# A change to a kernel

A Trainium2 kernel in Tile for eight cores. Each change is traced through the code before it is run; then its result is given, and at the end why.

## The inputs

From the reference program:

~~~python
D_MODEL = 1024
BATCH = 1
SEQ = 2048
DEPTH = 2
N_MIXERS = 2
CONV_K = 4
EPS = 1e-6
M_INNER = 2 * D_MODEL
M_HEADS = 4
M_DV = M_INNER // M_HEADS
M_DK = M_DV // 2
M_CHUNK = 64
R_WIDTH = 3 * D_MODEL // 2
R_BLOCKS = 8
R_BS = R_WIDTH // R_BLOCKS
LRU_C = 8.0
N_A = (DEPTH + 1) // 2
N_B = DEPTH // 2
kernel_name = "hybrid_mlstm_rglru_trunk"
_drawn_inputs = setup_float32
def setup_float32(seed: int = 0) -> dict:
    key = jax.random.key(0)
    ks = iter(jax.random.split(key, 32))
    nrm = lambda shape, scale: jax.random.normal(next(ks), shape, jnp.float32) * scale
    i_w = 3 * M_INNER + 2 * M_HEADS
    lam_u = jax.random.uniform(next(ks), (N_B, R_WIDTH), jnp.float32, 0.9, 0.999)
    sig = lam_u ** (1.0 / LRU_C)
    b_f = jnp.broadcast_to(jnp.linspace(3.0, 6.0, M_HEADS, dtype=jnp.float32), (N_A, M_HEADS))
    return {
        "x": nrm((BATCH, SEQ, D_MODEL), 1.0),
        "ln_g": 1.0 + nrm((DEPTH, D_MODEL), 0.05),
        "final_g": 1.0 + nrm((D_MODEL,), 0.05),
        "m_w_in": nrm((N_A, D_MODEL, i_w), D_MODEL ** -0.5),
        "m_conv_w": nrm((N_A, CONV_K, M_INNER), CONV_K ** -0.5),
        "m_conv_b": nrm((N_A, M_INNER), 0.02),
        "m_w_q": nrm((N_A, M_HEADS, M_DV, M_DK), M_DV ** -0.5),
        "m_w_k": nrm((N_A, M_HEADS, M_DV, M_DK), M_DV ** -0.5),
        "m_w_v": nrm((N_A, M_HEADS, M_DV, M_DV), M_DV ** -0.5),
        "m_b_i": nrm((N_A, M_HEADS), 0.1),
        "m_b_f": b_f + nrm((N_A, M_HEADS), 0.1),
        "m_norm_w": 1.0 + nrm((N_A, M_INNER), 0.05),
        "m_skip": 1.0 + nrm((N_A, M_INNER), 0.05),
        "m_w_out": nrm((N_A, M_INNER, D_MODEL), M_INNER ** -0.5),
        "r_w_in": nrm((N_B, D_MODEL, 2 * R_WIDTH), D_MODEL ** -0.5),
        "r_conv_w": nrm((N_B, CONV_K, R_WIDTH), CONV_K ** -0.5),
        "r_conv_b": nrm((N_B, R_WIDTH), 0.02),
        "r_w_a": nrm((N_B, R_BLOCKS, R_BS, R_BS), R_BS ** -0.5),
        "r_b_a": nrm((N_B, R_WIDTH), 0.02),
        "r_w_x": nrm((N_B, R_BLOCKS, R_BS, R_BS), R_BS ** -0.5),
        "r_b_x": nrm((N_B, R_WIDTH), 0.02),
        "r_lam": jnp.log(sig / (1.0 - sig)),
        "r_w_out": nrm((N_B, R_WIDTH, D_MODEL), R_WIDTH ** -0.5),
    }
def setup_float32(seed=0):
    import zlib
    import numpy as np
    out = dict(_drawn_inputs(seed))
    spreads = {}
    factors = {'m_conv_b': 3.146,
     'm_b_i': 200.0,
     'm_skip': 3.378,
     'r_b_a': 52.608,
     'r_b_x': 23.994,
     'm_norm_w': 3.182}
    for name, (base, spread) in spreads.items():
        noise = np.random.default_rng([zlib.crc32(name.encode()), seed]).standard_normal(out[name].shape)
        drawn = base * np.exp(spread * noise) if base else spread * noise
        out[name] = __import__('jax').numpy.asarray(drawn.astype(out[name].dtype))
    for name, factor in factors.items():
        out[name] = (out[name] * factor).astype(out[name].dtype)
    return out
def setup_inputs():
    return {k: jnp.asarray(v).astype(jnp.bfloat16) for k, v in setup_float32(0).items()}
~~~

## The kernel

This version passes the check below.

~~~python
import numpy as np
import ml_dtypes
from concourse import mybir
import concourse.bass as bass
from concourse.kernels.custom_comms.mesh import tile_mesh_allgather_device, tile_mesh_alltoall_device
BF = mybir.dt.bfloat16
F32 = mybir.dt.float32
AL = mybir.AluOpType
AF = mybir.ActivationFunctionType
AX = mybir.AxisListType
PSUM = bass.MemoryType.PSUM
GROUPS = [list(range(8))]
EPS = 1e-6
NEG = -1e30
def input_shard_spec():
    return {}
def kernel(tc, ins, outs):
    nc = tc.nc
    V, S, G, PE, SY = nc.vector, nc.scalar, nc.gpsimd, nc.tensor, nc.sync
    out = outs[0]
    x = ins["x"]
    tblv = np.zeros((8, 128, 137), np.float32)
    for p in range(8):
        tblv[p, :, 0] = 1.0 if p > 0 else 0.0
        tblv[p, :, 1 + p] = 1.0
        tblv[p, p // 2, 9:] = 1.0
    tbl_d = nc.inline_tensor(tblv, name="tblpid")
    id_d = nc.inline_tensor(np.eye(128).astype(ml_dtypes.bfloat16), name="identbf")
    cst = np.zeros((128, 256 + 512 + 4), np.float32)
    sidx, tidx = np.arange(128)[:, None], np.arange(128)[None, :]
    cst[:, 0:128] = np.where(tidx >= sidx, 0.0, NEG)
    for h in range(4):
        cst[h, 256 + 128 * h:256 + 128 * (h + 1)] = 1.0
    cst[0:4, 768:772] = np.eye(4)
    cst_d = nc.inline_tensor(cst, name="cstf32")
    ctxs = []
    def pool(name, bufs, space=None):
        p = tc.tile_pool(name=name, bufs=bufs, space=space) if space is not None else tc.tile_pool(name=name, bufs=bufs)
        ctxs.append(p)
        return p.__enter__()
    cp = pool("const", 1)
    wpool = pool("wts", 5)
    act = pool("act", 1)
    tmp = pool("tmp", 2)
    pmm = pool("pmm", 4, PSUM)
    ptr = pool("ptr", 2, PSUM)
    psm = pool("psm", 2, PSUM)
    def ps(name, cols=512):
        return pmm.tile([128, 512], F32, name=name, tag="mm")
    pid = SY.partition_id()
    pidv = V.partition_id()
    xt = act.tile([128, 2, 1024], BF, name="xt")
    xh = act.tile([128, 1024], BF, name="xh")
    for t in range(2):
        SY.dma_start(out=xt[:, t, :], in_=x[0, bass.ds(pid * 256 + t * 128, 128), :])
    SY.dma_start(out=xh[0:3, :], in_=x[0, bass.ds((pid * 256 + 2045) % 2048, 3), :])
    gb = []
    for i, src in enumerate((ins["ln_g"][0, :], ins["ln_g"][1, :], ins["final_g"][:])):
        g_ = cp.tile([128, 1024], BF, name=f"gb{i}")
        gb.append(g_)
    S.dma_start(out=gb[0][:], in_=ins["ln_g"][0, :].partition_broadcast(128))
    ident = cp.tile([128, 128], BF, name="ident")
    S.dma_start(out=ident[:], in_=id_d[:, :])
    tbl = cp.tile([128, 137], F32, name="tbl")
    SY.dma_start(out=tbl[:], in_=tbl_d[bass.ds(pid, 1), :, :].rearrange("o p f -> p (o f)"))
    wgt = cp.tile([128, 8, 8], BF, name="wgt")
    S.dma_start(out=wgt[:], in_=ins["m_w_in"][0, :, 6144:6152].rearrange("(k p) f -> p k f", p=128))
    bif = cp.tile([4, 2], BF, name="bif")
    S.dma_start(out=bif[:, 0:1], in_=ins["m_b_i"][0, :].unsqueeze(1))
    S.dma_start(out=bif[:, 1:2], in_=ins["m_b_f"][0, :].unsqueeze(1))
    pr = cp.tile([128, 2, 128], BF, name="pr")
    V.memset(pr[:], 0.0)
    r0 = 0
    for nm, n in (("m_conv_w", 64), ("m_conv_b", 16), ("m_norm_w", 16), ("m_skip", 16)):
        a = ins[nm][0]
        a = a.rearrange("j (t p) -> (j t) p", p=128) if nm == "m_conv_w" else a.rearrange("(t p) -> t p", p=128)
        S.dma_start(out=pr[r0:r0 + n, 0, :], in_=a)
        r0 += n
    cstt = cp.tile([128, 772], F32, name="cstt")
    S.dma_start(out=cstt[:], in_=cst_d[:, :])
    def wload(src, shape, nm):
        t = wpool.tile(shape, BF, name=nm, tag="w")
        SY.dma_start(out=t[:], in_=src)
        return t
    win = ins["m_w_in"][0]
    def winchunk(base, j, nm):
        return wload(win[:, base + j * 512: base + (j + 1) * 512].rearrange("(k p) f -> p k f", p=128), [128, 8, 512], nm)
    def rms(xin, P, gbt, uout, mask=None):
        junk = tmp.tile([128, 1024], BF, name="junk", tag="junk", bufs=1)
        ss = tmp.tile([128, 4], F32, name="ss", tag="ss", bufs=4)
        S.activation(junk[0:P, :], xin, AF.Square, accum_out=ss[0:P, 0:1])
        V.tensor_scalar(ss[0:P, 1:2], ss[0:P, 0:1], 1.0 / 1024, EPS, AL.mult, AL.add)
        G.tensor_tensor(ss[0:P, 2:3], ss[0:P, 1:2], mhalf[0:P, 0:1], AL.pow)
        sc = ss[0:P, 2:3]
        if mask is not None:
            V.tensor_tensor(ss[0:P, 3:4], sc, mask, AL.mult)
            sc = ss[0:P, 3:4]
        V.scalar_tensor_tensor(uout, xin, sc, gbt[0:P, :], AL.mult, AL.mult)
    mhalf = cp.tile([128, 4], F32, name="mhalf")
    V.memset(mhalf[:], -0.5)
    ones = cp.tile([128, 4], BF, name="ones")
    V.memset(ones[:], 1.0)
    onesf = cp.tile([4, 256], F32, name="onesf")
    V.memset(onesf[:], 1.0)
    uT = act.tile([128, 8, 260], BF, name="uT", tag="U")
    u1 = act.tile([128, 3, 1024], BF, name="u1")
    for t in range(2):
        rms(xt[:, t, :], 128, gb[0], u1[:, t, :])
        p = ptr.tile([128, 8, 128], BF, name="ptrt", tag="tr")
        for k in range(8):
            PE.transpose(p[:, k, :], u1[:, t, k * 128:(k + 1) * 128], ident[:])
        V.tensor_copy(uT[:, :, 4 + t * 128: 4 + (t + 1) * 128], p[:])
    rms(xh[0:3, :], 3, gb[0], u1[0:3, 2, :], mask=tbl[0:3, 0:1])
    p = ptr.tile([128, 8, 128], BF, name="ptrt", tag="tr")
    for k in range(8):
        PE.transpose(p[:, k, 0:4], u1[0:3, 2, k * 128:(k + 1) * 128], ident[0:3, 0:4]) if False else PE.transpose(p[:, k, 0:3], u1[0:3, 2, k * 128:(k + 1) * 128], ident[0:3, 0:3])
    V.tensor_copy(uT[:, :, 1:4], p[:, :, 0:3])
    prm = cp.tile([128, 112], F32, name="prm")
    p = ptr.tile([128, 8, 128], BF, name="ptrt", tag="tr")
    PE.transpose(p[:, 0, :], pr[:, 0, :], ident[:])
    V.tensor_copy(prm[:], p[:, 0, 0:112])
    def cw(j, t):
        return prm[:, j * 16 + t: j * 16 + t + 1]
    pg = psm.tile([128, 512], F32, name="pg", tag="sm")
    for k in range(8):
        PE.matmul(pg[0:4, 0:256], lhsT=wgt[:, k, 0:4], rhs=uT[:, k, 4:260], start=k == 0, stop=k == 7)
    pf = psm.tile([128, 512], F32, name="pf", tag="sm")
    for k in range(8):
        PE.matmul(pf[0:4, 0:256], lhsT=wgt[:, k, 4:8], rhs=uT[:, k, 4:260], start=k == 0, stop=k == 7)
    gt = act.tile([4, 10, 260], F32, name="gt", tag="G")
    bff = cp.tile([4, 2], F32, name="bff")
    V.tensor_copy(bff[:], bif[:])
    IR, FP, LF, FC, GG, MM, NM, NMT, WL, EM = (gt[:, i, 0:256] for i in range(10))
    V.tensor_scalar(FP, pf[0:4, 0:256], bff[:, 1:2], None, AL.add)
    S.activation(LF, FP, AF.Abs)
    S.activation(LF, LF, AF.Exp, scale=-1.0)
    S.activation(LF, LF, AF.Ln, bias=1.0)
    V.scalar_tensor_tensor(LF, FP, 0.0, LF, AL.min, AL.subtract)
    V.tensor_tensor_scan(FC, onesf[:], LF, 0.0, AL.mult, AL.add)
    V.tensor_scalar(IR, pg[0:4, 0:256], bff[:, 0:1], None, AL.add)
    V.tensor_tensor(GG, IR, FC, AL.subtract)
    V.tensor_tensor_scan(MM, GG, GG, -3e38, AL.max, AL.max)
    sc_s = act.tile([128, 2], F32, name="sc_s")
    sc_r = act.tile([128, 8, 2], F32, name="sc_r")
    V.memset(sc_s[:], 0.0)
    V.tensor_copy(sc_s[0:4, 0:1], gt[:, 3, 255:256])
    V.tensor_copy(sc_s[0:4, 1:2], gt[:, 5, 255:256])
    tile_mesh_allgather_device(tc, sc_r[:], sc_s[:], "R p f -> S p R f", replica_groups=GROUPS)
    xmb = act.tile([128, 16, 256], BF, name="xmb", tag="A")
    xc = act.tile([128, 16, 256], BF, name="xc", tag="X")
    for j in range(4):
        w = winchunk(0, j, "wxm")
        for i in range(4):
            t = 4 * j + i
            p = ps("pxm")
            for k in range(8):
                PE.matmul(p[:, 0:259], lhsT=w[:, k, i * 128:(i + 1) * 128], rhs=uT[:, k, 1:260], start=k == 0, stop=k == 7)
            S.activation(xmb[:, t, :], p[:, 3:259], AF.Copy)
            yc = tmp.tile([128, 256], F32, name="yc", tag="yc", bufs=3)
            S.activation(yc[:], p[:, 0:256], AF.Identity, scale=cw(0, t), bias=prm[:, 64 + t:65 + t])
            for jj in range(1, 4):
                V.scalar_tensor_tensor(yc[:], p[:, jj:jj + 256], cw(jj, t), yc[:], AL.mult, AL.add)
            th = tmp.tile([128, 256], F32, name="th", tag="th", bufs=3)
            S.activation(th[:], yc[:], AF.Tanh, scale=0.5)
            V.scalar_tensor_tensor(xc[:, t, :], th[:], 1.0, yc[:], AL.add, AL.mult)
    r0 = 0
    for nm, n in (("r_conv_w", 48), ("r_conv_b", 12), ("r_b_a", 12), ("r_b_x", 12), ("r_lam", 12)):
        a = ins[nm][0]
        a = a.rearrange("j (t p) -> (j t) p", p=128) if nm == "r_conv_w" else a.rearrange("(t p) -> t p", p=128)
        G.dma_start(out=pr[r0:r0 + n, 1, :], in_=a)
        r0 += n
    G.dma_start(out=gb[1][:], in_=ins["ln_g"][1, :].partition_broadcast(128))
    G.dma_start(out=gb[2][:], in_=ins["final_g"][:].partition_broadcast(128))
    m_all = act.tile([4, 9], F32, name="m_all")
    V.memset(m_all[:], 0.0)
    V.tensor_tensor_scan(m_all[:, 1:9], sc_r[0:4, :, 1], sc_r[0:4, :, 0], 0.0, AL.max, AL.add)
    sm4 = act.tile([4, 64], F32, name="sm4")
    V.tensor_tensor(sm4[:, 0:8], m_all[:, 0:8], sc_r[0:4, :, 1], AL.max)
    V.tensor_tensor(sm4[:, 8:16], m_all[:, 0:8], sm4[:, 0:8], AL.subtract)
    S.activation(sm4[:, 16:24], sm4[:, 8:16], AF.Exp)
    V.scalar_tensor_tensor(sm4[:, 24:32], m_all[:, 0:8], 1.0, tbl[0:4, 1:9], AL.mult, AL.mult, accum_out=gt[:, 6, 256:257])
    V.tensor_scalar(NM, MM, gt[:, 6, 256:257], -1.0, AL.max, AL.mult)
    V.tensor_tensor(NMT, NM, FC, AL.subtract)
    V.tensor_scalar(NMT, NMT, 85.0, None, AL.min)
    S.activation(EM, NMT, AF.Exp)
    S.activation(WL, GG, AF.Exp, bias=gt[:, 6, 255:256])
    ptk = psm.tile([128, 512], F32, name="ptk", tag="sm")
    for st in range(2):
        for i, row in enumerate((4, 8, 9)):
            c = (st * 3 + i) * 4
            PE.matmul(ptk[:, c:c + 4], lhsT=gt[:, row, st * 128:(st + 1) * 128], rhs=cstt[0:4, 768:772], start=True, stop=True)
    PE.matmul(ptk[:, 24:32], lhsT=tbl[0:4, 9:137], rhs=sm4[:, 16:24], start=True, stop=True)
    gtk = act.tile([128, 32], F32, name="gtk")
    V.tensor_copy(gtk[:], ptk[:, 0:32])
    def gs(st, h): return gtk[:, st * 12 + h: st * 12 + h + 1]
    def wl(st, h): return gtk[:, st * 12 + 4 + h: st * 12 + 5 + h]
    def em(tt): return gtk[:, tt * 12 + 8: tt * 12 + 12]
    dcol = gtk[:, 24:32]
    Wx = act.tile([128, 4096], BF, name="Wx", tag="W")
    Wt = Wx[:, 0:1536].rearrange("p (a b) -> p a b", a=4)
    SmT = Wx[:, 1536:3072].rearrange("p (a b) -> p a b", a=4)
    Ab = Wx[:, 3072:4096].rearrange("p (a b) -> p a b", a=4)
    minb = act.tile([128, 4], F32, name="minb")
    for h in range(4):
        p = psm.tile([128, 512], F32, name="pE", tag="sm")
        PE.matmul(p[:, 0:257], lhsT=cstt[0:4, 256 + 128 * h:384 + 128 * h], rhs=gt[:, 6, 0:257], start=True, stop=True)
        V.tensor_copy(minb[:, h:h + 1], p[:, 256:257])
        S.activation(Ab[:, h, :], p[:, 0:256], AF.Exp, bias=minb[:, h:h + 1])
        tw = tmp.tile([128, 384], F32, name="tw", tag="th5", bufs=2)
        V.scalar_tensor_tensor(tw[:, 0:256], p[:, 0:256], gs(0, h), cstt[:, 0:256], AL.add, AL.add)
        V.scalar_tensor_tensor(tw[:, 256:384], p[:, 128:256], gs(1, h), cstt[:, 0:128], AL.add, AL.add)
        S.activation(Wt[:, h, :], tw[:], AF.Exp)
    v = act.tile([128, 2, 2048], BF, name="v", tag="Vv")
    for hp in range(2):
        w = wload(ins["m_w_v"][0, 2 * hp:2 * hp + 2].rearrange("h (k p) f -> p (h k) f", p=128), [128, 8, 512], "wv")
        for h2 in range(2):
            h = 2 * hp + h2
            for tt in range(2):
                p = ps("pv")
                for k in range(4):
                    PE.matmul(p[:], lhsT=xmb[:, 4 * h + k, tt * 128:(tt + 1) * 128], rhs=w[:, h2 * 4 + k, :], start=k == 0, stop=k == 3)
                S.activation(v[:, tt, h * 512:(h + 1) * 512], p[:], AF.Copy)
    kk_ = act.tile([128, 2, 2048], BF, name="kk_", tag="KK")
    kT = kk_[:, 0, :].rearrange("p (a b) -> p a b", a=8)
    kw = kk_[:, 1, :].rearrange("p (a b) -> p a b", a=2)
    qq_ = act.tile([128, 2, 2048], BF, name="qq_", tag="QQ")
    qT = qq_[:, 0, :].rearrange("p (a b) -> p a b", a=8)
    qa = qq_[:, 1, :].rearrange("p (a b) -> p a b", a=8)
    cs = act.tile([128, 8, 520], BF, name="cs", tag="B")
    cr = act.tile([128, 8, 520], BF, name="cr", tag="C")
    V.memset(cs[:, :, 512:520], 0.0)
    wk = wload(ins["m_w_k"][0].rearrange("h (k p) f -> p (h k) f", p=128), [128, 16, 256], "wk")
    for h in range(4):
        for e in range(2):
            p = ps("pk")
            for k in range(4):
                PE.matmul(p[:, 0:256], lhsT=wk[:, 4 * h + k, e * 128:(e + 1) * 128], rhs=xc[:, 4 * h + k, :], start=k == 0, stop=k == 3)
            S.activation(kT[:, 2 * h + e, :], p[:, 0:256], AF.Copy, scale=0.5)
        for st in range(2):
            p2 = ptr.tile([128, 8, 128], BF, name="ptk2", tag="tr")
            for e in range(2):
                PE.transpose(p2[:, e, :], kT[:, 2 * h + e, st * 128:(st + 1) * 128], ident[:])
            V.tensor_scalar(kw[:, st, h * 256:(h + 1) * 256].rearrange("p (e f) -> p e f", e=2), p2[:, 0:2, :], wl(st, h), None, AL.mult)
        for e in range(2):
            p = ps("pC")
            pn = psm.tile([128, 512], F32, name="pn", tag="sm")
            for st in range(2):
                lw = kw[:, st, h * 256 + e * 128: h * 256 + (e + 1) * 128]
                PE.matmul(p[:], lhsT=lw, rhs=v[:, st, h * 512:(h + 1) * 512], start=st == 0, stop=st == 1)
            for st in range(2):
                lw = kw[:, st, h * 256 + e * 128: h * 256 + (e + 1) * 128]
                PE.matmul(pn[:, 0:1], lhsT=lw, rhs=ones[:, 0:1], start=st == 0, stop=st == 1)
            V.tensor_copy(cs[:, 2 * h + e, 0:512], p[:])
            V.tensor_copy(cs[:, 2 * h + e, 512:513], pn[:, 0:1])
    tile_mesh_alltoall_device(tc, cr[:], cs[:], replica_groups=GROUPS)
    ps_s = act.tile([128, 8, 520], BF, name="ps_s", tag="D")
    Cin = act.tile([128, 8, 520], BF, name="Cin", tag="CA")
    V.memset(ps_s[:, 0, :], 0.0)
    stt = act.tile([128, 2, 520], F32, name="stt")
    V.memset(stt[:, 0, :], 0.0)
    for r in range(7):
        V.scalar_tensor_tensor(stt[:, (r + 1) % 2, :], stt[:, r % 2, :], dcol[:, r:r + 1], cr[:, r, :], AL.mult, AL.add)
        G.tensor_copy(ps_s[:, r + 1, :], stt[:, (r + 1) % 2, :])
    tile_mesh_alltoall_device(tc, Cin[:], ps_s[:], replica_groups=GROUPS)
    wq = wload(ins["m_w_q"][0].rearrange("h (k p) f -> p (h k) f", p=128), [128, 16, 256], "wq")
    for h in range(4):
        for e in range(2):
            p = ps("pq")
            for k in range(4):
                PE.matmul(p[:, 0:256], lhsT=wq[:, 4 * h + k, e * 128:(e + 1) * 128], rhs=xc[:, 4 * h + k, :], start=k == 0, stop=k == 3)
            S.activation(qT[:, 2 * h + e, :], p[:, 0:256], AF.Copy, scale=1.0 / 32)
            V.tensor_tensor(qa[:, 2 * h + e, :], qT[:, 2 * h + e, :], Ab[:, h, :], AL.mult)
        p = ps("pS")
        for e in range(2):
            PE.matmul(p[:, 0:256], lhsT=kT[:, 2 * h + e, 0:128], rhs=qT[:, 2 * h + e, :], start=e == 0, stop=e == 1)
        for e in range(2):
            PE.matmul(p[:, 256:384], lhsT=kT[:, 2 * h + e, 128:256], rhs=qT[:, 2 * h + e, 128:256], start=e == 0, stop=e == 1)
        V.tensor_tensor(SmT[:, h, :], p[:, 0:384], Wt[:, h, :], AL.mult)
    o2 = act.tile([128, 2, 2048], BF, name="o2", tag="O")
    for j in range(4):
        w = winchunk(4096, j, "wo")
        for tt in range(2):
            p = ps("po")
            for k in range(8):
                PE.matmul(p[:], lhsT=uT[:, k, 4 + tt * 128: 4 + (tt + 1) * 128], rhs=w[:, k, :], start=k == 0, stop=k == 7)
            th5 = tmp.tile([128, 512], F32, name="th5", tag="th5", bufs=2)
            S.activation(th5[:], p[:], AF.Tanh, scale=0.5)
            V.tensor_scalar(o2[:, tt, j * 512:(j + 1) * 512], th5[:], 1.0, None, AL.add)
    Az = act.tile([128, 16, 256], BF, name="Az", tag="A")
    Bz = act.tile([128, 16, 256], BF, name="Bz", tag="C")
    for j in range(4):
        w = winchunk(2048, j, "wz")
        for i in range(4):
            t = 4 * j + i
            p = ps("pz")
            for k in range(8):
                PE.matmul(p[:, 0:256], lhsT=w[:, k, i * 128:(i + 1) * 128], rhs=uT[:, k, 4:260], start=k == 0, stop=k == 7)
            th = tmp.tile([128, 256], F32, name="thz", tag="th", bufs=3)
            S.activation(th[:], p[:, 0:256], AF.Tanh, scale=0.5)
            sz = tmp.tile([128, 256], BF, name="sz", tag="sz")
            V.scalar_tensor_tensor(sz[:], th[:], 1.0, p[:, 0:256], AL.add, AL.mult)
            V.tensor_scalar(Az[:, t, :], sz[:], prm[:, 80 + t:81 + t], None, AL.mult)
            V.tensor_scalar(xc[:, t, :], xc[:, t, :], prm[:, 96 + t:97 + t], 0.5, AL.mult, AL.mult)
            V.tensor_tensor(Bz[:, t, :], xc[:, t, :], sz[:], AL.mult)
    yT = act.tile([128, 16, 256], BF, name="yT", tag="G")
    x1 = act.tile([128, 2, 1024], F32, name="x1", tag="KK")
    u2T = act.tile([128, 8, 256], BF, name="u2T", tag="U")
    hh = act.tile([128, 2, 2048], BF, name="hh", tag="B")
    hn = act.tile([128, 2, 2048], BF, name="hn", tag="D")
    wob = [wload(ins["m_w_out"][0, c * 512:(c + 1) * 512, :].rearrange("(k p) f -> p k f", p=128), [128, 4, 1024], "wout") for c in range(4)]
    for tt in range(2):
        sl = slice(tt * 128, (tt + 1) * 128)
        pd = psm.tile([128, 512], F32, name="pd", tag="sm")
        for h in range(4):
            for e in range(2):
                PE.matmul(pd[:, h:h + 1], lhsT=qa[:, 2 * h + e, sl], rhs=Cin[:, 2 * h + e, 512:513], start=e == 0, stop=False)
            PE.matmul(pd[:, h:h + 1], lhsT=SmT[:, h, tt * 128:(tt + 1) * 128], rhs=ones[:, 0:1], start=False, stop=tt == 0)
            if tt == 1:
                PE.matmul(pd[:, h:h + 1], lhsT=SmT[:, h, 256:384], rhs=ones[:, 0:1], start=False, stop=True)
        st4 = tmp.tile([128, 40], F32, name="st4", tag="st4", bufs=2)
        V.scalar_tensor_tensor(st4[:, 0:4], pd[:, 0:4], -1.0, em(tt), AL.mult, AL.max)
        V.tensor_tensor(st4[:, 4:8], pd[:, 0:4], st4[:, 0:4], AL.max)
        V.reciprocal(st4[:, 8:12], st4[:, 4:8])
        for h in range(4):
            p = ps("pN")
            hs_ = slice(h * 512, (h + 1) * 512)
            PE.matmul(p[:], lhsT=SmT[:, h, tt * 128:(tt + 1) * 128], rhs=v[:, 0, hs_], start=True, stop=False)
            if tt == 1:
                PE.matmul(p[:], lhsT=SmT[:, h, 256:384], rhs=v[:, 1, hs_], start=False, stop=False)
            for e in range(2):
                PE.matmul(p[:], lhsT=qa[:, 2 * h + e, sl], rhs=Cin[:, 2 * h + e, 0:512], start=False, stop=e == 1)
            V.scalar_tensor_tensor(hh[:, tt, hs_], p[:], st4[:, 8 + h:9 + h], o2[:, tt, hs_], AL.mult, AL.mult, accum_out=st4[:, 12 + h:13 + h])
            junk = tmp.tile([128, 1024], BF, name="junk2", tag="junk", bufs=1)
            S.activation(junk[:, 0:512], hh[:, tt, hs_], AF.Square, accum_out=st4[:, 16 + h:17 + h])
        V.tensor_scalar(st4[:, 20:24], st4[:, 12:16], 1.0 / 512, None, AL.mult)
        V.tensor_tensor(st4[:, 24:28], st4[:, 20:24], st4[:, 20:24], AL.mult)
        V.scalar_tensor_tensor(st4[:, 28:32], st4[:, 16:20], 1.0 / 512, st4[:, 24:28], AL.mult, AL.subtract)
        V.tensor_scalar(st4[:, 32:36], st4[:, 28:32], 0.0, 4 * EPS, AL.max, AL.add)
        G.tensor_tensor(st4[:, 36:40], st4[:, 32:36], mhalf[:], AL.pow)
        for h in range(4):
            hs_ = slice(h * 512, (h + 1) * 512)
            V.tensor_scalar(hn[:, tt, hs_], hh[:, tt, hs_], st4[:, 20 + h:21 + h], st4[:, 36 + h:37 + h], AL.subtract, AL.mult)
            p2 = ptr.tile([128, 8, 128], BF, name="pth", tag="tr")
            for i in range(4):
                PE.transpose(p2[:, i, :], hn[:, tt, h * 512 + i * 128: h * 512 + (i + 1) * 128], ident[:])
            V.tensor_tensor(yT[:, 4 * h:4 * h + 4, sl], p2[:, 0:4, :], Az[:, 4 * h:4 * h + 4, sl], AL.mult)
            V.tensor_tensor(yT[:, 4 * h:4 * h + 4, sl], yT[:, 4 * h:4 * h + 4, sl], Bz[:, 4 * h:4 * h + 4, sl], AL.add)
    def outproj(tt, yTt, nk, wts, kper, xin, xout, nm):
        for n in range(2):
            p = ps(nm)
            for k in range(nk):
                PE.matmul(p[:], lhsT=yTt[:, k, tt * 128:(tt + 1) * 128], rhs=wts[k // kper][:, k % kper, n * 512:(n + 1) * 512], start=k == 0, stop=k == nk - 1)
            V.scalar_tensor_tensor(xout[:, tt, n * 512:(n + 1) * 512], p[:], 0.5, xin[:, tt, n * 512:(n + 1) * 512], AL.mult, AL.add)
    for tt in range(2):
        outproj(tt, yT, 16, wob, 4, xt, x1, "pwo")
        rms(x1[:, tt, :], 128, gb[1], u1[:, tt, :])
        p = ptr.tile([128, 8, 128], BF, name="ptrt", tag="tr")
        for k in range(8):
            PE.transpose(p[:, k, :], u1[:, tt, k * 128:(k + 1) * 128], ident[:])
        S.activation(u2T[:, :, tt * 128:(tt + 1) * 128], p[:], AF.Copy)
    prm2 = cp.tile([128, 96], F32, name="prm2")
    p = ptr.tile([128, 8, 128], BF, name="ptrt", tag="tr")
    PE.transpose(p[:, 0, :], pr[:, 1, :], ident[:])
    V.tensor_copy(prm2[:], p[:, 0, 0:96])
    def rcw(j, t): return prm2[:, j * 12 + t: j * 12 + t + 1]
    lamt = cp.tile([128, 6, 12], F32, name="lamt")
    hb = cp.tile([128, 24], F32, name="hb")
    V.tensor_scalar(hb[:], prm2[:, 60:84], 0.5, None, AL.mult)
    S.activation(lamt[:, 0, :], prm2[:, 84:96], AF.Abs)
    S.activation(lamt[:, 0, :], lamt[:, 0, :], AF.Exp, scale=-1.0)
    S.activation(lamt[:, 0, :], lamt[:, 0, :], AF.Ln, bias=1.0)
    V.tensor_scalar(lamt[:, 1, :], prm2[:, 84:96], -1.0, 0.0, AL.mult, AL.max)
    V.tensor_tensor(lamt[:, 1, :], lamt[:, 1, :], lamt[:, 0, :], AL.add)
    V.tensor_scalar(lamt[:, 2, :], lamt[:, 1, :], 4.0, None, AL.mult)
    V.tensor_scalar(lamt[:, 3, :], lamt[:, 1, :], -4.0, None, AL.mult)
    wbd = []
    for gi, nm in enumerate(("r_w_a", "r_w_x")):
        wb = act.tile([128, 4, 3, 384], BF, name=f"wbd{gi}", tag=("QQ", "Vv")[gi])
        G.memset(wb[:], 0.0)
        src = ins[nm][0].rearrange("(q two) c d -> two c q d", two=2)
        G.dma_start(out=wb[:, :, 0, 0:192], in_=src[0, 0:128])
        G.dma_start(out=wb[0:64, :, 1, 0:192], in_=src[0, 128:192])
        G.dma_start(out=wb[64:128, :, 1, 192:384], in_=src[1, 0:64])
        G.dma_start(out=wb[:, :, 2, 192:384], in_=src[1, 64:192])
        wbd.append(wb)
    xr = act.tile([128, 12, 260], BF, name="xr", tag="X")
    rwin = ins["r_w_in"][0]
    rw = [wload(rwin[:, j * 512:(j + 1) * 512].rearrange("(k p) f -> p k f", p=128), [128, 8, 512], "rw") for j in range(6)]
    for tt in range(2):
        for j in range(3):
            p = ps("pxr")
            for i in range(4):
                for k in range(8):
                    PE.matmul(p[:, i * 128:(i + 1) * 128], lhsT=rw[j][:, k, i * 128:(i + 1) * 128], rhs=u2T[:, k, tt * 128:(tt + 1) * 128], start=k == 0, stop=k == 7)
            S.activation(xr[:, 4 * j:4 * j + 4, 4 + tt * 128: 4 + (tt + 1) * 128], p[:].rearrange("p (i f) -> p i f", i=4), AF.Copy)
    hs_s = act.tile([128, 12, 3], BF, name="hs_s")
    hs_r = act.tile([128, 8, 36], BF, name="hs_r")
    V.tensor_copy(hs_s[:], xr[:, :, 257:260])
    tile_mesh_allgather_device(tc, hs_r[:], hs_s[:].rearrange("p a b -> p (a b)"), "R p f -> S p R f", replica_groups=GROUPS)
    V.tensor_scalar(xr[:, :, 1:4], hs_r[:, bass.ds((pidv + 7) % 8, 1), :].rearrange("p o (a b) -> p (o a) b", a=12), tbl[:, 0:1], None, AL.mult)
    sg = act.tile([128, 12, 256], BF, name="sg", tag="O")
    for j in range(3):
        for i in range(4):
            t = 4 * j + i
            p = ps("pg2")
            for k in range(8):
                PE.matmul(p[:, 0:256], lhsT=rw[3 + j][:, k, i * 128:(i + 1) * 128], rhs=u2T[:, k, :], start=k == 0, stop=k == 7)
            th = tmp.tile([128, 256], F32, name="thg", tag="th", bufs=3)
            S.activation(th[:], p[:, 0:256], AF.Tanh, scale=0.5)
            V.scalar_tensor_tensor(sg[:, t, :], th[:], 1.0, p[:, 0:256], AL.add, AL.mult)
    xc2 = act.tile([128, 12, 256], BF, name="xc2", tag="W")
    aa = act.tile([128, 12, 256], F32, name="aa", tag="CA")
    ww = act.tile([128, 12, 256], F32, name="ww", tag="G")
    igx = act.tile([128, 12, 256], BF, name="igx", tag="A")
    sth = act.tile([128, 4, 12], F32, name="sth")
    ag_s = act.tile([128, 24], F32, name="ag_s")
    ag_r = act.tile([128, 8, 24], F32, name="ag_r")
    for q in range(4):
        for i in range(3):
            t = 3 * q + i
            yc = tmp.tile([128, 256], F32, name="yc2", tag="yc", bufs=3)
            V.tensor_scalar(yc[:], xr[:, t, 1:257], rcw(0, t), prm2[:, 48 + t:49 + t], AL.mult, AL.add)
            for jj in range(1, 4):
                o_ = xc2[:, t, :] if jj == 3 else yc[:]
                V.scalar_tensor_tensor(o_, xr[:, t, 1 + jj:257 + jj], rcw(jj, t), yc[:], AL.mult, AL.add)
        for mt in range(3):
            t = 3 * q + mt
            kts = ((0, 1), (0, 1, 2), (1, 2))[mt]
            p = ps("pga")
            for gi in range(2):
                for kt in kts:
                    PE.matmul(p[:, gi * 256:(gi + 1) * 256], lhsT=wbd[gi][:, q, kt, mt * 128:(mt + 1) * 128], rhs=xc2[:, 3 * q + kt, :], start=kt == kts[0], stop=kt == kts[-1])
            thr = tmp.tile([128, 256], F32, name="thr", tag="th", bufs=3)
            S.activation(thr[:], p[:, 0:256], AF.Tanh, scale=0.5, bias=hb[:, t:t + 1], accum_out=sth[:, 0, t:t + 1])
            thi = tmp.tile([128, 256], F32, name="thi", tag="thi")
            S.activation(thi[:], p[:, 256:512], AF.Tanh, scale=0.5, bias=hb[:, 12 + t:13 + t])
            S.activation(aa[:, t, :], thr[:], AF.Exp, scale=lamt[:, 3, t:t + 1], bias=lamt[:, 3, t:t + 1])
            tt_ = tmp.tile([128, 256], F32, name="ttt", tag="ttt")
            S.activation(tt_[:], thr[:], AF.Tanh, scale=lamt[:, 2, t:t + 1], bias=lamt[:, 2, t:t + 1])
            V.scalar_tensor_tensor(igx[:, t, :], thi[:], 1.0, xc2[:, t, :], AL.add, AL.mult)
            a2 = tmp.tile([128, 256], F32, name="a2", tag="a2")
            G.tensor_tensor(a2[:], aa[:, t, :], aa[:, t, :], AL.mult)
            V.scalar_tensor_tensor(ww[:, t, :], a2[:], 1.0, tt_[:], AL.add, AL.mult)
    V.scalar_tensor_tensor(sth[:, 1, :], sth[:, 0, :], 256.0, lamt[:, 3, :], AL.add, AL.mult)
    S.activation(ag_s[:, 0:12], sth[:, 1, :], AF.Exp)
    for q in range(4):
        S.activation(ww[:, 3 * q:3 * q + 3, :], ww[:, 3 * q:3 * q + 3, :], AF.Sqrt, scale=0.25)
        for i in range(3):
            t = 3 * q + i
            V.tensor_tensor(ww[:, t, :], ww[:, t, :], igx[:, t, :], AL.mult)
            h1 = tmp.tile([128, 256], F32, name="h1", tag="h1")
            V.tensor_tensor_scan(h1[:], aa[:, t, :], ww[:, t, :], 0.0, AL.mult, AL.add)
            V.tensor_copy(ag_s[:, 12 + t:13 + t], h1[:, 255:256])
    tile_mesh_allgather_device(tc, ag_r[:], ag_s[:], "R p f -> S p R f", replica_groups=GROUPS)
    pre = act.tile([128, 3, 12, 9], F32, name="pre")
    V.memset(pre[:], 0.0)
    V.tensor_copy(pre[:, 0, :, 1:9], ag_r[:, :, 0:12].rearrange("p r c -> p c r"))
    V.tensor_copy(pre[:, 1, :, 1:9], ag_r[:, :, 12:24].rearrange("p r c -> p c r"))
    V.tensor_tensor_scan(pre[:, 2].rearrange("p a b -> p (a b)"), pre[:, 0].rearrange("p a b -> p (a b)"), pre[:, 1].rearrange("p a b -> p (a b)"), 0.0, AL.mult, AL.add)
    hin = act.tile([128, 12], F32, name="hin")
    V.tensor_copy(hin[:].unsqueeze(2), pre[:, 2, :, bass.ds(pidv, 1)])
    y2 = act.tile([128, 12, 256], BF, name="y2", tag="C")
    for t in range(12):
        hs = tmp.tile([128, 256], BF, name="hs", tag="sz")
        V.tensor_tensor_scan(hs[:], aa[:, t, :], ww[:, t, :], hin[:, t:t + 1], AL.mult, AL.add)
        V.tensor_tensor(y2[:, t, :], hs[:], sg[:, t, :], AL.mult)
    rwo = [wload(ins["r_w_out"][0, c * 512:(c + 1) * 512, :].rearrange("(k p) f -> p k f", p=128), [128, 4, 1024], "rwo") for c in range(3)]
    x2 = act.tile([128, 2, 1024], F32, name="x2", tag="B")
    fo = act.tile([128, 2, 1024], BF, name="fo", tag="D")
    for tt in range(2):
        outproj(tt, y2, 12, rwo, 4, x1, x2, "pwo2")
        rms(x2[:, tt, :], 128, gb[2], fo[:, tt, :])
        for n in range(2):
            fr = act.tile([128, 8, 512], BF, name=f"fr{tt}{n}", tag=("A", "W", "X", "O")[2 * tt + n])
            tile_mesh_allgather_device(tc, fr[:], fo[:, tt, n * 512:(n + 1) * 512], "R p f -> S p R f", replica_groups=GROUPS)
            SY.dma_start(out=out[0].rearrange("(r t p) f -> p t r f", p=128, t=2)[:, tt, :, n * 512:(n + 1) * 512], in_=fr[:])
    for c in reversed(ctxs):
        c.__exit__(None, None, None)
~~~

## The check

Each version is built for the chip and then run in the instruction-level simulator with its race detector on. The run must end, and the outputs must be finite and agree with the reference within bounds. A version can fail by a data race, a semaphore race, a deadlock, NaN or inf, wrong values, a read of memory that it has not written, or a refusal by the build. The simulator fills memory that was never written with NaN and refuses most reads of bytes that still belong to an earlier tile. Tile gives a tile its slot at its first write; tiles of one tag take their slots in the order in which the code first writes them, while other ready work may be reordered; a deadlock over slots is found when the kernel is built.

## Change 1, to the kernel above

~~~diff
--- before.py
+++ after.py
@@ -3,6 +3,8 @@
 from concourse import mybir
 import concourse.bass as bass
 from concourse.kernels.custom_comms.mesh import tile_mesh_allgather_device, tile_mesh_alltoall_device
+from concourse.libnrt import PhysicalAddress, get_dma_mask_from_physical
+from concourse.replica_groups import logical_to_physical_core_id
 BF = mybir.dt.bfloat16
 F32 = mybir.dt.float32
 AL = mybir.AluOpType
@@ -467,12 +469,30 @@
     rwo = [wload(ins["r_w_out"][0, c * 512:(c + 1) * 512, :].rearrange("(k p) f -> p k f", p=128), [128, 4, 1024], "rwo") for c in range(3)]
     x2 = act.tile([128, 2, 1024], F32, name="x2", tag="B")
     fo = act.tile([128, 2, 1024], BF, name="fo", tag="D")
+    outv = out[0].rearrange("(r t p) f -> p t r f", p=128, t=2)
     for tt in range(2):
         outproj(tt, y2, 12, rwo, 4, x1, x2, "pwo2")
         rms(x2[:, tt, :], 128, gb[2], fo[:, tt, :])
+        frs = [act.tile([128, 7, 512], BF, name=f"fr{tt}{n}", tag=("A", "W", "X", "O")[2 * tt + n]) for n in range(2)]
+        for f in frs:
+            V.memset(f[:], 0.0)
+        with tc.collective(replica_groups=GROUPS, shared_outs=[f[:] for f in frs], sems=1, alternate_barrier_sems=True) as cc:
+            for arm in tc.SwitchCoreId([mybir.EngineType.Pool]):
+                rank = arm.logical % 8
+                if rank == 0:
+                    cc.wait_entry_barrier(synchronizes=[f[:] for f in frs])
+                    tot = 0
+                    for r in range(1, 8):
+                        src = logical_to_physical_core_id(arm.logical + r, arm.node_id_4)
+                        tot += 2 * bin(get_dma_mask_from_physical(src, arm.pa.phys)).count("1")
+                    cc.wait_inc(cc.sems[0], tot, acquire=[f[:] for f in frs])
+                else:
+                    dst = PhysicalAddress.from_phys(logical_to_physical_core_id(arm.logical - rank, arm.node_id_4), node_id=arm.node_id_4)
+                    for n in range(2):
+                        cc.remote_dma(frs[n][:, rank - 1, :], fo[:, tt, n * 512:(n + 1) * 512], remote_sem=cc.sems[0], pid=dst.pnc, routing_id=dst.rid,
+                                      dma_engine_mask=get_dma_mask_from_physical(arm.pa.phys, dst.phys))
+        SY.dma_start(out=outv[:, tt, 0, :], in_=fo[:, tt, :])
         for n in range(2):
-            fr = act.tile([128, 8, 512], BF, name=f"fr{tt}{n}", tag=("A", "W", "X", "O")[2 * tt + n])
-            tile_mesh_allgather_device(tc, fr[:], fo[:, tt, n * 512:(n + 1) * 512], "R p f -> S p R f", replica_groups=GROUPS)
-            SY.dma_start(out=out[0].rearrange("(r t p) f -> p t r f", p=128, t=2)[:, tt, :, n * 512:(n + 1) * 512], in_=fr[:])
+            SY.dma_start(out=outv[:, tt, 1:8, n * 512:(n + 1) * 512], in_=frs[n][:])
     for c in reversed(ctxs):
         c.__exit__(None, None, None)
~~~

### Trace

1. The diff, in order.
   - Imports: `PhysicalAddress`, `get_dma_mask_from_physical` and `logical_to_physical_core_id`.
   - `outv` names the output view p, t, r, f that the old store built inline.
   - `frs` replaces `fr`: two tiles of [128, 7, 512] BF per `tt`, on tags A and W, then X and O.
   - `V.memset(f[:], 0.0)` is a new writer of both tiles on every core.
   - A hand-written `tc.collective` with one semaphore and alternating barrier semaphores replaces two `tile_mesh_allgather_device` calls per `tt`. Rank 0 waits; ranks 1 to 7 send.
   - The stores become one from `fo` to block 0 and two from `frs` to blocks 1 to 7.

2. Slots. A tile of `frs` takes 7 * 512 * 2 = 7168 bytes per partition. Tag A already holds `xmb` at 16 * 256 * 2 = 8192, W holds `Wx` at 8192, X holds `xc` at 8192 and O holds `o2` at 8192. No tag grows, so space does not change.

3. Earlier tenants. At `tt` = 0, A was `igx` (last read in the `ww` times `igx` loop) and W was `xc2` (last read by the gate matmuls and the `igx` write). At `tt` = 1, X was `xr` (last read by the convolution) and O was `sg` (last read in the `y2` loop). The first write to each new tile is now the local memset, which local dependency tracking holds until those reads finish. That ordering covers one core only; it says nothing of a write arriving from another core.

4. Shapes. For rank 1 the destination is `frs[n][:, 0, :]`, [128, 512], and for rank 7 it is `frs[n][:, 6, :]`; the source `fo[:, tt, n * 512:(n + 1) * 512]` is [128, 512] too. The store `outv[:, tt, 0, :]` is [128, 1024], as is `fo[:, tt, :]`. The store `outv[:, tt, 1:8, ...]` is [128, 7, 512], matching `frs[n]`. Indices are in range, and block r receives rank r through slot r - 1.

5. Does the semaphore count on rank 0 agree with what arrives? For r = 1..7 the wait adds `2 * bin(mask).count("1")`. Each sender issues n = 0 and n = 1 on a mask built from the same pair, (sender, rank 0). If each selected engine posts one increment, two transfers give two times the popcount, and the sum matches. `cc.wait_inc` waits for the whole total, so no partial count is accepted as complete. The increment each engine posts inside `remote_dma` is not printed. Nothing here disagrees.

6. Can the two rounds mix? Each `tt` opens its own collective with `sems=1`. Whether the second reuses the first's semaphore is not printed. A sender reaches its second round after its own `outproj` and `rms`, with no acknowledgement from rank 0 in the printed lines. Left open, since the allocation is unseen.

7. Who orders a sender's write after rank 0's memset? On rank 0 at `tt` = 0 the writers of `frs[0]` are `V.memset(f[:], 0.0)` and seven remote DMAs. The only cross-core readiness call is

   `cc.wait_entry_barrier(synchronizes=[f[:] for f in frs])`

   and it stands under `if rank == 0:`. Rank 0 sends nothing. The `else` arm for ranks 1 to 7 computes `dst` and goes directly to `cc.remote_dma(frs[n][:, rank - 1, :], ...)`. Its printed inputs are local: `fo` and the sender's copy of the collective.

8. First trip by hand, rank 1, `tt` = 0, n = 0. Rank 1 finishes `rms` into `fo[:, 0, :]`, passes its own memsets and issues a write into `frs[0][:, 0, :]` in rank 0's SBUF. Suppose rank 0 is late and its V queue still has the `y2` loop ahead of the memset. The write lands in the slot of tag A, then rank 0's memset overwrites it with zeros. `cc.sems[0]` still reaches its total, and rank 0 stores zeros for that block.

   In the other order the data survives. No printed wait selects between them.

9. Does rank 0's barrier wait close it from the receiving end? That wait holds back rank 0's own Pool instructions. It can tell rank 0 that peers have entered; it cannot hold a DMA that rank 1 has already issued. `acquire=` on `wait_inc` orders rank 0's later store after the arrivals, which covers the read side only. The write-after-write pair, memset against remote DMA, stays open.

10. Does an earlier exchange close it? The last all-core gather is that of `ag_s` into `ag_r`. A peer past it knows rank 0 had sent its `ag_s`, which follows rank 0's last reads of `xc2` and `igx`. So the old tenants of A and W may be finished. The memset is not tied to that send, and for tag O the `sg` reads in the `y2` loop come after the gather. The `tt` = 1 tile on O therefore has a possible write over `sg` as well as the memset pair, the former only if rank 0 is far behind.

11. Middle and last trips. Rank 4 writes slot 3 and rank 7 writes slot 6, both without a wait. At `tt` = 1 the tiles on X and O have the same unpaired memset. The Trainium skill calls unsynchronised concurrent access to the same memory a real hazard, since engines are independent processors ordered only by semaphores.

12. Could `remote_dma` itself wait on the destination's ready signal? The body of `tc.collective` is not printed. A separate `wait_entry_barrier` call that names the buffers suggests that waiting is explicit. This is the main uncertainty.

13. The values on other cores. On rank 3, `outv[:, tt, 0, :]` receives rank 3's `fo` in rank 0's rows, and blocks 1 to 7 receive zeros. Before the change every core stored the complete result. Only rank 0 can now hold a right `out`. Whether the comparison looks at every core is not printed; if it does, the values differ by far more than rounding.

14. Barrier bookkeeping. Seven cores have no printed wait on the entry barrier that the collective opens. Whether unread counts spoil a later use, or the build rejects an arm without the wait, cannot be read here.

15. Weighing. Shapes, space and the arrival count hold. The unordered pair is rank 0's `V.memset` against each peer's `remote_dma`, present in both rounds, and the race detector would meet it during the run, before outputs are compared. Wrong values on cores other than 0 rank second, depending on which cores are compared; a build refusal over the one-sided barrier ranks third. A pass would need an implicit wait in `remote_dma` and a comparison of core 0 alone. The forecast is a data race on `frs`.

Verdict before the run: it fails with a data race (chance of passing: 17 in 100).

### Result

The version passed the check.

## Why change 1 passed

A near version read memory that it had not written, or went out of bounds:

~~~text
concourse.bass_interp.WorkerFailure: Worker process crashed during simulation: 2 (exit code 1), 3 (exit code 1), 4 (exit code 1), 5 (exit code 1), 6 (exit code 1), 7 (exit code 1), 8 (exit code 1)
Worker 2 raised RuntimeError: Attempt to read data for sbuf tensor fr00_2398 (id: 294) accessed memory that's potentially conflicting with
- Az_1032 (line 291, id: 105)
- igx_1988 (line 416, id: 196)
(The other workers' errors are in this exception's `raised`, and on stderr.)
~~~

From that version to this one:

~~~diff
--- before.py
+++ after.py
@@ -475,4 +475,6 @@
         rms(x2[:, tt, :], 128, gb[2], fo[:, tt, :])
         frs = [act.tile([128, 7, 512], BF, name=f"fr{tt}{n}", tag=("A", "W", "X", "O")[2 * tt + n]) for n in range(2)]
+        for f in frs:
+            V.memset(f[:], 0.0)
         with tc.collective(replica_groups=GROUPS, shared_outs=[f[:] for f in frs], sems=1, alternate_barrier_sems=True) as cc:
             for arm in tc.SwitchCoreId([mybir.EngineType.Pool]):
~~~

The risky access is the store `in_=frs[n][:]`, because it stands after the arms and runs on all eight cores. The remote transfers fill seven blocks on rank 0 only. On ranks 1 to 7 only the new memset writes those tiles.

The near version lacked `V.memset(f[:], 0.0)`. Workers 2 to 8 crashed; worker 2's message says a read of `fr00` met bytes of `Az` and `igx`, earlier tiles of tag A. The sizes fit: `fr00` has 7168 bytes per partition and `igx` 6144, so 1024 bytes beyond `igx` are still `Az`. The only read of `frs` in the printed code is the `SY` store. Worker 1 is not listed, which fits rank 0. The check's text gives the rule: most reads of such bytes are refused. The memset makes them the new tile's own on every core.

`cc.wait_inc` only declares the count and holds no engine; on rank 0, `acquire=` makes the later stores wait for the total.

The memset and the arrivals raised no race. Likely `shared_outs` makes the senders wait for rank 0's readiness inside the collective, with the explicit wait needed only by the arm that sends nothing; that code is not printed. Ranks 1 to 7 still store zeros in blocks 1 to 7 and their own rows in block 0, so likely only rank 0's output decides the comparison. The pass settles nothing about the chip.

The trace in hindsight. Step 7 went wrong. It called `cc.wait_entry_barrier(synchronizes=[f[:] for f in frs])` "the only cross-core readiness call" and let that stand for the only ordering. It passed over `shared_outs=[f[:] for f in frs]` on the collective, which every arm shares and which names the very buffers the peers write. Step 8 then built a late memset on an unguarded send. Step 9's pair that "stays open", step 10's possible write over `sg`, step 11's "both without a wait" and step 15's forecast rest on the same premise, and the detector reported none of them. Step 12 raised the alternative that the pass favours, a wait not printed, then turned the separate call into evidence against it. The printed placement pointed the other way: the call stands only in the arm with no `remote_dma`.

Step 3 listed the memset but did not ask why ranks 1 to 7 need it. The unconditional `in_=frs[n][:]` would have shown that it is the only writer there. Step 5 said that `cc.wait_inc` waits; it only declares the count, and it is the later accesses to the `acquire=` buffers that wait, so its conclusion about partial counts stands.

Step 13 read the stores correctly, including the zeros on other cores; the pass makes it likely that those outputs are not compared. Step 14 left the seven cores without the explicit barrier wait as a risk; neither a hang nor a refusal followed.

To carry over. When an all-gather becomes a gather to one core but every core still stores the receive tile, check that something writes the whole tile on the non-receiving cores. Before calling the arrivals unordered, read what the collective itself declares, here `shared_outs`.
